# A change to a kernel

A Trainium2 kernel in Tile for eight cores. Each change is traced through the code before it is run; then its result is given, and at the end why.

## The inputs

From the reference program:

~~~python
D_MODEL = 1024
BATCH = 1
SEQ = 512
DEPTH = 2
GRID_W = 64
N_MIXERS = 4
GROUP_WIDTH = D_MODEL // N_MIXERS
HEAD_DIM = 64
Q_BLOCK = 128
EPS = 1e-6
NA_HEADS = GROUP_WIDTH // HEAD_DIM
NA_WIN_ROWS = 8
NA_WIN_COLS = 16
DIFF_HEADS = GROUP_WIDTH // HEAD_DIM
DIFF_QK_DIM = HEAD_DIM // 2
DIFF_V_DIM = HEAD_DIM
GQA_HEADS = GROUP_WIDTH // HEAD_DIM
GQA_KV_HEADS = GQA_HEADS // 2
ROPE_THETA = 10000.0
MLA_HEADS = GROUP_WIDTH // HEAD_DIM
MLA_Q_LORA = GROUP_WIDTH
MLA_KV_LORA = GROUP_WIDTH // 2
MLA_NOPE_DIM = HEAD_DIM
MLA_ROPE_DIM = HEAD_DIM // 2
MLA_V_DIM = HEAD_DIM
D_FF = -(-8 * D_MODEL // (3 * 256)) * 256
IN_SIZES = (
    NA_HEADS * HEAD_DIM, NA_HEADS * HEAD_DIM, NA_HEADS * HEAD_DIM,
    DIFF_HEADS * 2 * DIFF_QK_DIM, DIFF_HEADS * 2 * DIFF_QK_DIM, DIFF_HEADS * DIFF_V_DIM,
    GQA_HEADS * HEAD_DIM, GQA_KV_HEADS * HEAD_DIM, GQA_KV_HEADS * HEAD_DIM,
    MLA_Q_LORA, MLA_KV_LORA, MLA_ROPE_DIM,
)
IN_WIDTH = sum(IN_SIZES)
def setup_float32(seed: int = 0) -> dict:
    key = jax.random.key(0)
    ks = jax.random.split(key, 21)
    def normal(k, shape, scale):
        return scale * jax.random.normal(k, shape, jnp.float32)
    def gain(k, shape):
        return 1.0 + normal(k, shape, 0.05)
    return {
        "x": normal(ks[0], (BATCH, SEQ, D_MODEL), 1.0),
        "pre_mix_norm": gain(ks[1], (DEPTH, D_MODEL)),
        "w_in": normal(ks[2], (DEPTH, D_MODEL, IN_WIDTH), D_MODEL ** -0.5),
        "na_rel_bias": normal(ks[3], (DEPTH, NA_HEADS, 2 * NA_WIN_ROWS - 1, 2 * NA_WIN_COLS - 1), 0.1),
        "diff_lambda_q1": normal(ks[4], (DEPTH, DIFF_QK_DIM), 0.1),
        "diff_lambda_k1": normal(ks[5], (DEPTH, DIFF_QK_DIM), 0.1),
        "diff_lambda_q2": normal(ks[6], (DEPTH, DIFF_QK_DIM), 0.1),
        "diff_lambda_k2": normal(ks[7], (DEPTH, DIFF_QK_DIM), 0.1),
        "diff_subln": gain(ks[8], (DEPTH, DIFF_V_DIM)),
        "gqa_q_norm": gain(ks[9], (DEPTH, HEAD_DIM)),
        "gqa_k_norm": gain(ks[10], (DEPTH, HEAD_DIM)),
        "mla_q_norm": gain(ks[11], (DEPTH, MLA_Q_LORA)),
        "mla_kv_norm": gain(ks[12], (DEPTH, MLA_KV_LORA)),
        "mla_w_uq": normal(ks[13], (DEPTH, MLA_Q_LORA, MLA_HEADS * (MLA_NOPE_DIM + MLA_ROPE_DIM)), MLA_Q_LORA ** -0.5),
        "mla_w_ukv": normal(ks[14], (DEPTH, MLA_KV_LORA, MLA_HEADS * (MLA_NOPE_DIM + MLA_V_DIM)), MLA_KV_LORA ** -0.5),
        "w_o": normal(ks[15], (DEPTH, MIX_WIDTH, D_MODEL), MIX_WIDTH ** -0.5),
        "post_mix_norm": gain(ks[16], (DEPTH, D_MODEL)),
        "pre_ffn_norm": gain(ks[17], (DEPTH, D_MODEL)),
        "ffn_w_gate_up": normal(ks[18], (DEPTH, D_MODEL, 2 * D_FF), D_MODEL ** -0.5),
        "ffn_w_down": normal(ks[19], (DEPTH, D_FF, D_MODEL), D_FF ** -0.5),
        "post_ffn_norm": gain(ks[20], (DEPTH, D_MODEL)),
    }
def setup_float32(seed=0):
    import zlib
    import numpy as np
    out = dict(_drawn_inputs(seed))
    spreads = {}
    factors = {'na_rel_bias': 3.024,
     'diff_lambda_q2': 15.057,
     'gqa_q_norm': 8.0,
     'gqa_k_norm': 8.0,
     'mla_q_norm': 7.344,
     'mla_kv_norm': 4.343,
     'diff_lambda_q1': 2.822}
    for name, (base, spread) in spreads.items():
        noise = np.random.default_rng([zlib.crc32(name.encode()), seed]).standard_normal(out[name].shape)
        drawn = base * np.exp(spread * noise) if base else spread * noise
        out[name] = __import__('jax').numpy.asarray(drawn.astype(out[name].dtype))
    for name, factor in factors.items():
        out[name] = (out[name] * factor).astype(out[name].dtype)
    return out
def setup_inputs():
    return {k: jnp.asarray(v).astype(jnp.bfloat16) for k, v in setup_float32(0).items()}
~~~

## The kernel

This version passes the check below.

~~~python
import math
import numpy as np
import concourse.bass as bass
from concourse import mybir
ACTF = mybir.ActivationFunctionType
ALU = mybir.AluOpType
AX = mybir.AxisListType
BF = mybir.dt.bfloat16
F16 = mybir.dt.float16
F32 = mybir.dt.float32
RG = [list(range(8))]
EPS = 1e-6
NEG = -30000.0
L = 2
def input_shard_spec():
    r8 = ("core_a", "core_b", "hbm")
    return {
        "x": (None, r8, None),
        "na_rel_bias": (None, ("core_a", "core_b"), None, None),
    }
def _tables():
    t = np.arange(64)
    pf = np.zeros((8, 128, 1088), np.float16)
    pw = np.zeros((8, 128, 192), np.float32)
    kpos = np.arange(512)
    for r in range(8):
        h, g = divmod(r, 2)
        slope = 2.0 ** (-8.0 * (h + 1) / 4)
        q = np.arange(128)
        for i in range(2):
            qpos = 64 * (4 * i + q // 32) + 32 * g + q % 32
            pf[r, :, 512 * i : 512 * i + 512] = -slope * np.abs(qpos[:, None] - kpos[None, :])
        c = 32 * g + q % 32
        cs = np.clip(c - 8, 0, 48)
        cc = np.arange(64)
        ok = (cc[None, :] >= cs[:, None]) & (cc[None, :] < cs[:, None] + 16)
        pf[r, :, 1024:] = np.where(ok, 0.0, NEG)[::-1]
        inv = 10000.0 ** (-np.arange(0, 32, 2, dtype=np.float64) / 32)
        for half, pos in ((0, np.full(64, r)), (1, t)):
            ang = pos[:, None] * inv[None, :]
            co, si = np.cos(ang), np.sin(ang)
            b = 32 * half
            pw[r, 64:128, b : b + 32] = np.concatenate([co, co], 1)
            pw[r, 64:128, 64 + b : 96 + b] = np.concatenate([-si, si], 1)
        ang = (64 * r + t)[:, None] * inv[None, :]
        for b in (0, 64):
            pw[r, b : b + 64, 128:160] = np.concatenate([np.cos(ang), np.cos(ang)], 1)
            pw[r, b : b + 64, 160:192] = np.concatenate([-np.sin(ang), np.sin(ang)], 1)
    ident = np.eye(128)
    cf = np.concatenate([ident, ident[::-1], -ident], 1).astype(np.float16)
    pair = (np.arange(128)[:, None] % 64 == np.arange(128)[None, :] % 64).astype(np.float32)
    qsc = np.where(np.arange(128) < 64, 64.0**-0.5, 32.0**-0.5).astype(np.float32)[:, None]
    cw = np.concatenate([pair, qsc], 1)
    return dict(pf=pf, pw=pw, cf=cf, cw=cw)
def kernel(tc, ins, outs):
    nc = tc.nc
    out = outs[0]
    pid = nc.partition_id()
    T = {k: nc.inline_tensor(v, name="tab_" + k) for k, v in _tables().items()}
    zconst = nc.inline_tensor(np.zeros((2048,), mybir.dt.np(BF)), name="tab_zero")
    from contextlib import ExitStack
    es = ExitStack()
    with es:
        cp = es.enter_context(tc.sbuf_pool(name="const", bufs=1))
        wp = es.enter_context(tc.sbuf_pool(name="wts", bufs=1))
        w2p = es.enter_context(tc.sbuf_pool(name="wts2", bufs=2))
        sp = es.enter_context(tc.sbuf_pool(name="work", bufs=1))
        s2 = es.enter_context(tc.sbuf_pool(name="work2", bufs=2))
        s4 = es.enter_context(tc.sbuf_pool(name="work4", bufs=4))
        s6p = es.enter_context(tc.sbuf_pool(name="work6", bufs=6))
        pp = es.enter_context(tc.psum_pool(name="ps1", bufs=7))
        idle = es.enter_context(tc.psum_pool(name="ps_idle", bufs=1)).tile([128, 384], F32, name="idle")
        def one(shape, dt=F32):
            return pp.tile(shape, dt, name="one")
        def dep(a, b, sync):
            cls = mybir.DependencyClass.Sync if sync else mybir.DependencyClass.NoSync
            tc.add_manual_dep(a.ins, b.ins.name, mybir.DependencyInfo(cls, mybir.DependencyReason.DATA), reason="phase")
        def load(out, in_, gate=None, **kw):
            d = nc.sync.dma_start(out=out, in_=in_, **kw)
            if gate is not None:
                dep(d, gate, True)
            return d
        xb = cp.tile([128, 512], BF, name="xb")
        load(xb[:], ins["x"][0].rearrange("t (b c) -> b t c", b=2))
        def pload(out, in_):
            nc.gpsimd.dma_start(out=out, in_=in_)
        nrm = cp.tile([128, 4, L, 512], BF, name="nrm")
        lv = cp.tile([128, 4, L, 32], BF, name="lv")
        sb = cp.tile([128, L, 64], BF, name="sb")
        zs = nc.dram_tensor("zsrc", [2, 1024], BF)
        zf = nc.dram_tensor("zfix", [2, 640], BF)
        pload(zs[:, 0:160], zconst[0:320].rearrange("(l n) -> l n", l=2))
        pload(zs[:, 625:1024], zconst[0:798].rearrange("(l n) -> l n", l=2))
        pload(zs[:, 160 : 160 + 465], ins["na_rel_bias"][:, 0].rearrange("l a b -> l (a b)"))
        pload(zf[:, :], zs[:, bass.ds(96 - 32 * (pid % 2), 640)])
        bnr = cp.tile([32, L, 15, 64], BF, name="bnr")
        for l in range(L):
            pload(bnr[:, l], bass.AP(zf, 640 * l + 64 + 15 - 31, [[1, 32], [31, 15], [1, 64]]))
        for i, nm in enumerate(("diff_lambda_q1", "diff_lambda_k1", "diff_lambda_q2", "diff_lambda_k2")):
            pload(lv[:, i], bass.AP(ins[nm], 0, [[0, 128], [32, L], [1, 32]]))
        pload(sb[:], bass.AP(ins["diff_subln"], 0, [[0, 128], [64, L], [1, 64]]))
        def load_norm(i, nm, ls, eng):
            for k in range(ls.start, ls.stop):
                eng.dma_start(out=nrm[:, i, k, :], in_=bass.AP(ins[nm], 1024 * k, [[512, 2], [0, 64], [1, 512]]))
        def const(name, cols, dt, percore, eng):
            t = cp.tile([128, cols], dt, name="c_" + name)
            src = T[name]
            eng.dma_start(out=t[:], in_=src[bass.ds(pid, 1)].rearrange("z a b -> (z a) b") if percore else src[:, :])
            return t
        load_norm(0, "pre_mix_norm", slice(0, 1), nc.sync)
        cw = const("cw", 129, F32, False, nc.sync)
        cf = cp.tile([128, 384], F16, name="c_cf")
        pair = cw[:, 0:128]
        i16, rev = cf[:, 0:128], cf[:, 128:256]
        epsc = cp.tile([128, 2], F32, name="epsc")
        nc.vector.memset(epsc[:, 0:1], EPS)
        nc.vector.memset(epsc[:, 1:2], 4 * EPS)
        def load_in(l, part, gate=None):
            wi = ins["w_in"][l].rearrange("(k p) c -> p k c", p=128)
            cols, step, segs = {
                "w1": (1024, 4, ((0, 0, 512), (512, 768, 512))),
                "w2": (928, 2, ((0, 1536, 928),)),
                "w3": (512, 4, ((0, 512, 256), (256, 1280, 256))),
            }[part]
            t = wp.tile([128, 8, cols], BF, name=part)
            first = l == 0 and part == "w1"
            for a in range(0, 8, step):
                for d, s, n in segs:
                    load(t[:, a : a + step, d : d + n], wi[:, a : a + step, s : s + n], gate)
                    if first:
                        load(cf[:], T["cf"][:, :])
                        first = False
            return t
        def load_up(l, gate=None):
            uq = wp.tile([128, 2, 384], BF, name="uq")
            load(uq[:], ins["mla_w_uq"][l].rearrange("(k p) c -> p k c", p=128), gate)
            ukv = wp.tile([128, 512], BF, name="ukv")
            load(ukv[:], ins["mla_w_ukv"][l], gate)
            return uq, ukv
        def load_out(l):
            wo = wp.tile([128, 4, 2, 1024], BF, name="wo")
            wov = ins["w_o"][l].rearrange("(m h p) d -> m p h d", m=4, h=4)
            def part(k, j, gate):
                m = ((1, 0), (2, 3))[k][j]
                load(wo[64 * j : 64 * j + 64, :, k, :], wov[m], gate)
            return wo, part
        def load_gu(l, gate):
            gu = wp.tile([128, 8, 2, 352], BF, name="gu")
            gv = ins["ffn_w_gate_up"][l].rearrange("(k p) (u f) -> p k u f", p=128, u=2)
            for a in (0, 4):
                for u in range(2):
                    load(gu[:, a : a + 4, u, :], gv[:, a : a + 4, u, bass.ds(pid * 352, 352)], gate)
            return gu
        def load_dn(l, gate):
            wd = wp.tile([128, 3, 1024], BF, name="wd")
            dv = ins["ffn_w_down"][l].rearrange("(r f) d -> r f d", r=8)[bass.ds(pid, 1)].rearrange("r f d -> (r f) d")
            load(wd[:, 0:2, :], dv[0:256].rearrange("(t p) d -> p t d", p=128), gate)
            load(wd[0:96, 2, :], dv[256:352], gate)
            return wd
        win = {}
        state = {}
        win["w1", 0] = load_in(0, "w1")
        pw = const("pw", 192, F32, True, nc.sync)
        gc, gs, mc, msn = pw[64:128, 0:64], pw[64:128, 64:128], pw[:, 128:160], pw[:, 160:192]
        lnw = cp.tile([64, L, 384], BF, name="lnw")
        w6 = cp.tile([128, 2, L, 64], BF, name="w6")
        for i, nm in enumerate(("gqa_q_norm", "gqa_k_norm")):
            load(w6[64:128, i], bass.AP(ins[nm], 0, [[0, 64], [64, L], [1, 64]]))
        win["w2", 0] = load_in(0, "w2")
        load(lnw[:, :, 0:256], bass.AP(ins["mla_q_norm"], 0, [[0, 64], [256, L], [1, 256]]))
        load(lnw[:, :, 256:384], bass.AP(ins["mla_kv_norm"], 0, [[0, 64], [128, L], [1, 128]]))
        wup = {}
        pf = cp.tile([128, 1088], F16, name="c_pf")
        an = pf[:, 0:1024].rearrange("p (i k) -> p i k", i=2)
        mn = pf[:, 1024:1088]
        def load_late(gate):
            load(pf[:], T["pf"][bass.ds(pid, 1)].rearrange("z a b -> (z a) b"), gate)
            wup[0] = load_up(0, gate)
            win["w3", 0] = load_in(0, "w3", gate)
        def load_norms():
            load_norm(0, "pre_mix_norm", slice(1, 2), nc.sync)
            load_norm(1, "post_mix_norm", slice(0, 2), nc.sync)
            load_norm(2, "pre_ffn_norm", slice(0, 2), nc.sync)
            load_norm(3, "post_ffn_norm", slice(0, 2), nc.sync)
        ACT = {"last": nc.scalar.preload_act_table_set("natural_log_exp_and_others")}
        def act(*a, **k):
            i = nc.scalar.activation(*a, **k)
            return i
        def rstd(dst, src, scale, eps, bias=0.0):
            i = act(dst, src, ACTF.Ln, scale=scale, bias=eps)
            dep(i, ACT["last"], False)
            return act(dst, dst, ACTF.Exp, scale=-0.5, bias=bias)
        def rotary_tables(l):
            B = slice(64, 128)
            tc_l = cp.tile([128, 6, 64], F32, name=f"tcs{l}")
            ts_l = cp.tile([128, 6, 64], F32, name=f"tss{l}")
            for a, b, j in ((0, 4, 0), (4, 6, 1)):
                nc.vector.tensor_tensor(tc_l[B, a:b], gc.unsqueeze(1).to_broadcast([64, b - a, 64]),
                                        w6[B, j, l, :].unsqueeze(1).to_broadcast([64, b - a, 64]), op=ALU.mult)
                ws = s2.tile([128, 64], F32, name="ws")
                gv = gs.rearrange("p (b s e) -> p b s e", b=2, s=2)
                wv = w6[B, j, l, :].rearrange("p (b s e) -> p b s e", b=2, s=2)
                wsv = ws[B].rearrange("p (b s e) -> p b s e", b=2, s=2)
                for s in range(2):
                    nc.vector.tensor_tensor(wsv[:, :, s, :], gv[:, :, s, :], wv[:, :, 1 - s, :], op=ALU.mult)
                nc.vector.tensor_copy(ts_l[B, a:b], ws[B].unsqueeze(1).to_broadcast([64, b - a, 64]))
            state["rot", l] = tc_l, ts_l
        def bias_tables(l):
            bn_l = cp.tile([128, 2, 512], F16, name=f"bn{l}")
            ps = []
            for i in range(2):
                p = one([128, 512])
                for a in range(4):
                    d = 7 - 4 * i - a
                    rows = p[32 * a : 32 * a + 32, :].rearrange("p (r c) -> p r c", r=8)
                    nc.tensor.matmul(rows, rev[0:32, 96:128], bnr[:, l, d : d + 8, :], start=True, stop=False)
                    nc.tensor.matmul(rows, rev[0:32, 96:128], mn[0:32].unsqueeze(1).to_broadcast([32, 8, 64]),
                                     start=False, stop=True)
                ps.append(p)
            def copy():
                for i in range(2):
                    nc.scalar.copy(bn_l[:, i, :], ps[i][:])
                state["bias", l] = bn_l
            return copy
        def lambda_tables(l):
            lp = sp.tile([128, 2, 32], F32, name="lp")
            nc.vector.tensor_tensor(lp[:], lv[:, 0::2, l, :], lv[:, 1::2, l, :], op=ALU.mult)
            ls = sp.tile([128, 2], F32, name="lsum")
            nc.vector.tensor_reduce(ls[:], lp[:], axis=AX.X, op=ALU.add)
            le = sp.tile([128, 2], F32, name="le")
            act(le[:], ls[:], ACTF.Exp)
            linit = 0.8 - 0.6 * math.exp(-0.3 * l)
            nl = cp.tile([128, 1], F32, name=f"nlam{l}")
            nc.vector.scalar_tensor_tensor(nl[:], le[:, 1:2], -linit, le[:, 0:1], op0=ALU.add, op1=ALU.subtract)
            sl = cp.tile([128, 64], F32, name=f"sub{l}")
            nc.vector.tensor_scalar(sl[:], sb[:, l, :], 1.0 - linit, None, op0=ALU.mult)
            state["lam", l] = nl, sl
        turn = [0]
        def exchange(dst, src, **kw):
            turn[0] += 1
            with tc.collective(replica_groups=RG, shared_outs=[dst], sems=1, stream=turn[0] % 3) as cc:
                (recv,) = cc.sems
                inc = cc.remote_dma_broadcast_einops(dst, src, remote_sem=recv, **kw)
                return cc.wait_inc(recv, inc, acquire=[dst])
        def a2a(dst, src, pat, **sizes):
            return exchange(dst, src, rearrange=pat, sizes=sizes or None)
        def gather(dst, src, pat):
            return exchange(dst, src, repeat=pat)
        def warm(n):
            for _ in range(n):
                nc.tensor.matmul(idle[:], i16, cf[:], start=True, stop=True)
        def row_stat(parts):
            tot = one([128, 1])
            n = len(parts)
            sums = []
            def add(i):
                nc.tensor.matmul(tot[:], pair, sums[i][:], start=i == 0, stop=i == n - 1)
            for i, (src, cs, emit) in enumerate(parts):
                emit()
                if i:
                    add(i - 1)
                junk = sp.tile([128, 512], F16, name="junk")
                sums.append(s4.tile([128, 1], F32, name="ss"))
                act(junk[:, cs], src, ACTF.Square, accum_out=sums[i][:])
                yield i, src, cs
            add(n - 1)
            yield tot, None, None
        def to_T(z, r, fill):
            hn = sp.tile([128, 512], F16, name="hn", tag="hn")
            nc.vector.tensor_scalar(hn[:, 0:256], z[:, 0:256], r[:], None, op0=ALU.mult)
            act(hn[:, 256:512], z[:, 256:512], ACTF.Copy, scale=r[:])
            pt = one([128, 4, 2, 64], F16)
            for j in range(4):
                nc.tensor.transpose(pt[:, j].rearrange("p b t -> p (b t)"), hn[:, 128 * j : 128 * j + 128], i16)
            if fill:
                warm(2)
            hT = s2.tile([128, 2, 4, 64], F16, name="hT")
            nc.vector.tensor_copy(hT[:], pt[:].rearrange("p j b t -> p b j t"))
            return hT
        def norm_T(xcur, w):
            xw = s2.tile([128, 512], F32, name="xw", tag="xw")
            nc.vector.tensor_tensor(xw[:], xcur, w, op=ALU.mult)
            *_, (tot, _, _) = row_stat([(xcur, slice(0, 512), lambda: None)])
            r = s2.tile([128, 1], F32, name="rstd")
            rstd(r[:], tot[:], 1.0 / 1024, epsc[:, 0:1])
            sx = s2.tile([128, 1], F32, name="sx")
            nc.vector.tensor_scalar(sx[:], tot[:], 1.0 / 1024, None, op0=ALU.mult)
            return to_T(xw, r, False), sx
        def premul(xcur, wn):
            xwn = sp.tile([128, 512], F32, name="xwn", tag="xwn")
            nc.vector.tensor_tensor(xwn[:], xcur, wn, op=ALU.mult)
            return xwn
        def residual(parts, xcur, w, eps):
            yw = s2.tile([128, 512], F32, name="yw", tag="xw")
            for i, src, cs in row_stat(parts):
                if cs is not None:
                    nc.vector.tensor_tensor(yw[:, cs], src, w[:, cs], op=ALU.mult)
            r = s2.tile([128, 1], F32, name="rstd")
            rstd(r[:], i[:], 1.0 / 1024, eps)
            xn = sp.tile([128, 512], BF, name="xo", tag="hn")
            nc.vector.scalar_tensor_tensor(xn[:], yw[:], r[:], xcur, op0=ALU.mult, op1=ALU.add)
            return xn
        def residual_norm(parts, xcur, sx, w, wn, xwn, eps, fill):
            n = len(parts)
            bc = one([128, 2])
            yw = s2.tile([128, 512], F32, name="yw", tag="xw")
            yz = sp.tile([128, 512], F32, name="yz", tag="yz")
            r = s2.tile([128, 1], F32, name="rstd")
            sxe = s2.tile([128, 1], F32, name="sxe")
            nc.vector.tensor_scalar(sxe[:], sx[:], EPS, None, op0=ALU.add)
            b2 = [s4.tile([128, 2], F32, name="b2") for _ in parts]
            def moment(i, c, other):
                cs = parts[i][1]
                j = sp.tile([128, 512], F32, name="j2", tag=f"u{2 * c}")
                init = b2[i - 1][:, c : c + 1] if i else 0.0
                nc.vector.tensor_tensor_reduce(j[:, cs], yw[:, cs], other[:, cs], (2.0 - c) / 1024, init, ALU.mult, ALU.add,
                                               b2[i][:, c : c + 1])
            def first_square():
                j = sp.tile([128, 512], F32, name="j3", tag="u3")
                cs = parts[0][1]
                act(j[:, cs], yw[:, cs], ACTF.Square, scale=1.0 / 32, accum_out=b2[0][:, 1:2])
            def weighted(i):
                src, cs, _ = parts[i]
                nc.vector.tensor_tensor(yw[:, cs], src, w[:, cs], op=ALU.mult)
                if i < n - 1:
                    nc.gpsimd.tensor_tensor(yz[:, cs], yw[:, cs], wn[:, cs], op=ALU.mult)
            if n == 2:
                parts[0][2]()
                weighted(0)
                tot = one([128, 1])
                ss = [s4.tile([128, 1], F32, name="ss") for _ in parts]
                parts[1][2]()
                for i in (1, 0):
                    src, cs, _ = parts[i]
                    junk = sp.tile([128, 512], F16, name="junk")
                    act(junk[:, cs], src, ACTF.Square, accum_out=ss[i][:])
                    nc.tensor.matmul(tot[:], pair, ss[i][:], start=i == 1, stop=i == 0)
                weighted(1)
                first_square()
                rstd(r[:], tot[:], 1.0 / 1024, eps)
                for i in range(2):
                    moment(i, 0, xcur)
            else:
                for i, src, cs in row_stat(parts):
                    if cs is None:
                        break
                    if i == 1:
                        first_square()
                    weighted(i)
                    moment(i, 0, xcur)
                    if 0 < i < n - 1:
                        moment(i, 1, yw)
                warm(2)
                rstd(r[:], i[:], 1.0 / 1024, eps)
            moment(n - 1, 1, yw)
            nc.tensor.matmul(bc[:], pair, b2[n - 1][:], start=True, stop=True)
            cs = parts[-1][1]
            nc.vector.tensor_tensor(yz[:, cs], yw[:, cs], wn[:, cs], op=ALU.mult)
            warm(fill)
            t = s2.tile([128, 1], F32, name="tq")
            nc.vector.tensor_scalar(t[:], bc[:, 1:2], r[:], bc[:, 0:1], op0=ALU.mult, op1=ALU.add)
            r2 = s2.tile([128, 1], F32, name="rstd2")
            act(r2[:], t[:], ACTF.Ln, scale=r[:], bias=sxe[:])
            act(r2[:], r2[:], ACTF.Exp, scale=-0.5)
            z = sp.tile([128, 512], F32, name="z", tag="u1")
            for cs in (slice(256, 512), slice(0, 256)):
                nc.vector.scalar_tensor_tensor(z[:, cs], yz[:, cs], r[:], xwn[:, cs], op0=ALU.mult, op1=ALU.add)
            sn = s2.tile([128, 1], F32, name="sx")
            hT = to_T(z, r2, True)
            xn = s2.tile([128, 512], F32, name="xres", tag="xres")
            nc.vector.scalar_tensor_tensor(xn[:], yw[:], r[:], xcur, op0=ALU.mult, op1=ALU.add)
            nc.vector.tensor_scalar(sn[:], t[:], r[:], sx[:], op0=ALU.mult, op1=ALU.add)
            return xn, sn, hT
        def qv(t, pos):
            b = t.shape[2] // 32
            return t[:].rearrange("p r (a b) -> p r a b", b=b)[:, :, :, pos]
        def kv(t, pos):
            b = t.shape[2] // 64
            return t[:].rearrange("p r (a b) -> p r a b", b=b)[:, :, :, pos]
        snd_nd = cp.tile([64, 8, 256], F16, name="snd_nd")
        snd_gq = cp.tile([64, 8, 128], F16, name="snd_gq")
        snd_ml = cp.tile([96, 8, 128], F16, name="snd_ml")
        rq_nd = cp.tile([128, 8, 256], F16, name="rq_nd")
        rq_gq = cp.tile([128, 8, 128], F16, name="rq_gq")
        rq_ml = cp.tile([128, 8, 128], F16, name="rq_ml")
        nc.gpsimd.memset(rq_nd[64:128], 0.0)
        nc.gpsimd.memset(rq_gq[64:128], 0.0)
        nc.gpsimd.memset(rq_ml[96:128], 0.0)
        nc.vector.memset(qv(snd_nd, 2)[32:64], 0.0)
        nc.vector.memset(qv(snd_nd, 3)[0:32], 0.0)
        nc.vector.memset(qv(snd_nd, 7), 0.0)
        nc.vector.memset(qv(snd_gq, 3), 0.0)
        nc.vector.memset(qv(snd_ml, 3), 0.0)
        rv = []
        for m in range(2):
            t = cp.tile([128, 4, 130], F16, name=f"rv{m}")
            nc.vector.memset(t[:, :, 0:1], 1.0)
            nc.vector.memset(t[:, :, 129:130], 1.0)
            rv.append(t)
        snd_va = cp.tile([64, 8, 128], F16, name="snd_va")
        snd_vb = cp.tile([128, 8, 128], F16, name="snd_vb")
        VP = "R (p j) S f -> S (R p) j f"
        def pieces(cols, emit):
            res = []
            for i, n in enumerate(cols):
                t = one([128, n])
                res.append((t[:], slice(sum(cols[:i]), sum(cols[:i]) + n), lambda i=i, t=t: emit(i, t[:])))
            return res
        def layer(l, xcur, sx, hT, last):
            A, B = slice(0, 64), slice(64, 128)
            if l == 0:
                rotary_tables(0)
                lambda_tables(0)
            def proj(jobs, ks=range(8)):
                for k in ks:
                    lhs = hT[:, k // 4, k % 4, :]
                    for out_, wt, a, b in jobs:
                        nc.tensor.matmul(out_, lhs, wt[:, k, a:b], start=k == 0, stop=k == 7)
            def rep(ap, n):
                return ap.unsqueeze(2).to_broadcast([ap.shape[0], 4, 2, n])
            def hg_(ap):
                return ap.rearrange("p (h g) c -> p h g c", g=2)
            def split_q(ap):
                return ap.rearrange("p h (g t) -> p h g t", g=2)
            R2 = range(2)
            ob = sp.tile([128, 2, 256], F16, name="ob")
            ro = []
            wo, wo_part = load_out(l)
            def scores(rq, qp, kp, i):
                s = one([128, 512])
                qa = qv(rq, qp).rearrange("p r t -> p (r t)")
                mm = nc.tensor.matmul(s[:], qa[:, 128 * i : 128 * i + 128], kv(rq, kp).rearrange("p r t -> p (r t)"),
                                      start=True, stop=True)
                return s, mm
            def prob_max(s, bias):
                m = s4.tile([128, 1], F32, name="m")
                if bias is None:
                    nc.vector.tensor_reduce(m[:], s[:], axis=AX.X, op=ALU.max, negate=True)
                    return s, m, 1.0
                sb_ = s4.tile([128, 512], F32, name="sb_")
                nc.vector.tensor_tensor_reduce(sb_[:], s[:], bias, -1.0, 3.0e38, ALU.add, ALU.min, m[:])
                return sb_, m, -1.0
            def prob_exp(a, sums=None):
                src, m, sc = a
                p = s6p.tile([128, 512], F16, name="p")
                act(p[:], src[:], ACTF.Exp, bias=m[:], scale=sc, **({} if sums is None else dict(accum_out=sums)))
                return p
            def transposed(p):
                t = one([128, 4, 128], F16)
                pj = p[:].rearrange("p (n j) -> p n j", j=4)
                for j in range(4):
                    nc.tensor.transpose(t[:, j, :], pj[:, :, j], i16)
                return t
            last_copy = [None]
            def take(t, dve):
                e = s4.tile([128, 4, 128], F16, name="e")
                if dve:
                    nc.vector.tensor_copy(e[:], t[:])
                else:
                    last_copy[0] = nc.scalar.copy(e[:], t[:])
                return e
            def weigh(o, e, val):
                for j in range(4):
                    nc.tensor.matmul(o, e[:, j, :], val[:, j, :], start=j == 0, stop=j == 3)
            def send_o(k):
                tp = one([128, 2, 128], F16)
                for i in R2:
                    nc.tensor.transpose(tp[:, i, :], ob[:, i, 128 * k : 128 * k + 128], i16)
                ot = sp.tile([128, 8, 32], F16, name=f"ot{k}")
                nc.scalar.copy(ot[:], tp[:].rearrange("p i (r t) -> p (i r) t", r=4))
                rk = sp.tile([128, 8, 32], F16, name=f"ro{k}")
                a2a(rk[:], ot[:], "R p S f -> S p R f")
                ro.append(rk[:].rearrange("p (h g) t -> p h (g t)", g=2))
            def finish(o, col, lo):
                rl = s2.tile([128, 2], F32, name="rl")
                c = 0 if lo else 64
                nc.vector.reciprocal(rl[:].unsqueeze(2), o[:, :, c : c + 1])
                nc.vector.tensor_tensor(ob[:, :, col : col + 64], o[:, :, 1:65] if lo else o[:, :, 0:64],
                                        rl[:].unsqueeze(2).to_broadcast([128, 2, 64]), op=ALU.mult)
            v_na, v_df, v_gq, v_ml = rv[0][:, :, 0:65], rv[0][:, :, 65:129], rv[1][:, :, 0:65], rv[1][:, :, 65:130]
            p1 = one([128, 512])
            proj(((p1[A, :], win["w1", l], 0, 512), (p1[B, :], win["w1", l], 512, 1024)))
            qk1 = sp.tile([128, 512], F16, name="qk1", tag="hn")
            nc.scalar.copy(qk1[:], p1[:])
            p2a, p2b = one([128, 512]), one([128, 512])
            p2 = ((p2a[A, 0:416], win["w2", l], 512, 928), (p2b[B, :], win["w2", l], 0, 512))
            proj(p2, range(0, 4))
            ptq, ptk = one([64, 4, 128], F16), one([64, 4, 128], F16)
            for j in range(8):
                nc.tensor.transpose((ptk if j >= 4 else ptq)[:, j % 4, :], qk1[:, 64 * j : 64 * j + 64], i16)
            proj(p2, range(4, 8))
            p3 = one([128, 256])
            def p3j():
                return ((p3[A, :], win["w3", l], 0, 256), (p3[B, :], win["w3", l], 256, 512))
            if l > 0:
                proj(p3j())
            sc_na, sc_df = 64.0**-0.5, 32.0**-0.5
            act(hg_(qv(snd_nd, 2))[0:32], split_q(ptq[0:32, :, 64:128]), ACTF.Copy, scale=sc_df)
            act(hg_(qv(snd_nd, 3))[32:64], split_q(ptq[32:64, :, 64:128]), ACTF.Copy, scale=sc_df)
            act(hg_(qv(snd_nd, 6)), split_q(ptq[:, :, 0:64]), ACTF.Copy, scale=sc_na)
            nc.vector.tensor_copy(hg_(kv(snd_nd, 0)), rep(ptk[:, :, 64:128], 64))
            kd = nc.vector.tensor_copy(hg_(kv(snd_nd, 1)), rep(ptk[:, :, 0:64], 64))
            a2a(rq_nd[0:64], snd_nd[:], "R p S f -> S p R f")
            if l == 0:
                load_late(kd)
            sq = sp.tile([128, 384], F32, name="sq", tag="u3")
            r6 = sp.tile([128, 6], F32, name="r6")
            s6 = sp.tile([128, 6], F32, name="s6")
            act(sq[A, 0:256], p2a[A, 0:256], ACTF.Square, scale=1.0 / 16, accum_out=s6[A, 0:1])
            act(sq[A, 256:384], p2a[A, 256:384], ACTF.Square, scale=128.0**-0.5, accum_out=s6[A, 1:2])
            rstd(r6[A, 0:2], s6[A, 0:2], 1.0, epsc[A, 0:1])
            act(sq[B], p2b[B, 0:384], ACTF.Square, scale=0.125)
            tc_l, ts_l = state["rot", l]
            t1 = sp.tile([128, 6, 64], F32, name="t1", tag="u1")
            t2 = sp.tile([128, 6, 64], F32, name="t2", tag="u2")
            p2v = p2b[B, 0:384].rearrange("p (h d) -> p h d", d=64)
            xv = p2b[B, 0:384].rearrange("p (h b s e) -> p (h b) s e", b=2, s=2, e=16)
            sv2 = ts_l[B].rearrange("p h (b s e) -> p (h b) s e", b=2, s=2)
            tv = t2[B].rearrange("p h (b s e) -> p (h b) s e", b=2, s=2)
            cn = sp.tile([64, 384], F16, name="cn")
            for j, (a, b) in enumerate(((0, 256), (256, 384))):
                nc.vector.scalar_tensor_tensor(cn[:, a:b], p2a[A, a:b], r6[A, j : j + 1], lnw[:, l, a:b],
                                               op0=ALU.mult, op1=ALU.mult)
            ct_p = one([128, 3, 64], F16)
            for j in range(3):
                nc.tensor.transpose(ct_p[:, j, :], cn[:, 128 * j : 128 * j + 128], i16[A, A])
            nc.vector.tensor_reduce(s6[B], sq[B].rearrange("p (h d) -> p h d", d=64), axis=AX.X, op=ALU.add)
            rstd(r6[B], s6[B], 1.0, epsc[B, 0:1])
            ct = sp.tile([128, 3, 64], F16, name="ct")
            nc.vector.tensor_copy(ct[:], ct_p[:])
            nc.vector.tensor_tensor(t1[B], p2v, tc_l[B], op=ALU.mult)
            for s in R2:
                nc.vector.tensor_tensor(tv[:, :, s, :], xv[:, :, 1 - s, :], sv2[:, :, s, :], op=ALU.mult)
            nc.gpsimd.tensor_tensor(t1[B], t1[B], t2[B], op=ALU.add)
            kr = sp.tile([64, 32], F32, name="kr")
            k1 = sp.tile([64, 32], F32, name="k1")
            krs = sp.tile([64, 32], F16, name="krs")
            krp = sp.tile([64, 32], F32, name="krp")
            nc.scalar.copy(krp[:], p2a[A, 384:416])
            nc.gpsimd.tensor_tensor(k1[:], krp[:], mc[A, :], op=ALU.mult)
            for s in R2:
                nc.gpsimd.tensor_tensor(kr[:, 16 * s : 16 * s + 16], krp[:, 16 - 16 * s : 32 - 16 * s],
                                        msn[A, 16 * s : 16 * s + 16], op=ALU.mult)
            nc.gpsimd.tensor_tensor(krs[:], k1[:], kr[:], op=ALU.add)
            vg = sp.tile([128, 128], F16, name="vg")
            nc.scalar.copy(vg[B], p2b[B, 384:512])
            nc.gpsimd.tensor_copy(snd_vb[B, :, 0:64].rearrange("p (v q) c -> p v q c", q=4),
                                  vg[B].rearrange("p (v d) -> p v d", v=2).unsqueeze(2).to_broadcast([64, 2, 4, 64]))
            def copy_va():
                va = sp.tile([128, 256], F16, name="va")
                if l > 0:
                    nc.scalar.copy(va[:], p3[:])
                for m in R2:
                    dst = snd_va[:, :, 64 * m : 64 * m + 64].rearrange("p (h g) c -> p h g c", g=2)
                    rows = slice(64 * m, 64 * m + 64)
                    if l > 0:
                        nc.gpsimd.tensor_copy(dst, rep(va[rows, :].rearrange("p (h d) -> p h d", h=4), 64))
                    else:
                        vi = act(dst, rep(p3[rows, :].rearrange("p (h d) -> p h d", h=4), 64), ACTF.Copy)
                a2a(rv[0][:, :, 1:129], snd_va[:], VP, p=16)
                return vi if l == 0 else None
            if l > 0:
                copy_va()
            sd, pm = {}, {}
            for b in R2:
                sd[0, b], mm = scores(rq_nd, 2 + b, 0, 0)
                if b == 0:
                    if l == 0:
                        load_norms()
                    else:
                        wo_part(0, 0, mm)
                        wo_part(0, 1, mm)
                pm[0, b] = prob_max(sd[0, b], an[:, 0, :])
            uq, ukv = wup[l]
            ub, ua = one([128, 512]), one([128, 512])
            for k in R2:
                nc.tensor.matmul(ua[A, 0:384], ct[:, k, :], uq[:, k, :], start=k == 0, stop=k == 1)
            nc.tensor.matmul(ub[B, :], ct[:, 2, :], ukv[:], start=True, stop=True)
            uqv = ua[A, 0:384].rearrange("p (h d) -> p h d", h=4)
            ukvv = ub[B, :].rearrange("p (h d) -> p h d", h=4)
            gq = sp.tile([128, 6, 64], F16, name="gq")
            nc.vector.tensor_tensor(gq[B], t1[B], r6[B, :].unsqueeze(2).to_broadcast([64, 6, 64]), op=ALU.mult)
            mqk = sp.tile([128, 4, 128], F16, name="mqk")
            mq2 = sp.tile([64, 4, 96], F16, name="mq2")
            def rotate_q():
                q1 = sp.tile([64, 4, 32], F32, name="q1")
                q2 = sp.tile([64, 4, 32], F32, name="q2")
                nc.vector.tensor_tensor(q1[:], uqv[:, :, 64:96], mc[A, :].unsqueeze(1).to_broadcast([64, 4, 32]), op=ALU.mult)
                for s in R2:
                    nc.vector.tensor_tensor(q2[:, :, 16 * s : 16 * s + 16], uqv[:, :, 80 - 16 * s : 96 - 16 * s],
                                            msn[A, 16 * s : 16 * s + 16].unsqueeze(1).to_broadcast([64, 4, 16]), op=ALU.mult)
                nc.vector.tensor_tensor(mq2[:, :, 64:96], q1[:], q2[:], op=ALU.add)
            if l == 0:
                rotate_q()
            for b in R2:
                sd[1, b], _ = scores(rq_nd, 2 + b, 0, 1)
            pdf, suma, sumb = {}, s2.tile([128, 2], F32, name="suma"), s2.tile([128, 2], F32, name="sumb")
            for b in R2:
                pdf[0, b] = prob_exp(pm[0, b], (suma, sumb)[b][:, 0:1])
                pm[1, b] = prob_max(sd[1, b], an[:, 1, :])
            if l > 0:
                warm(3)
            else:
                bias_copy = bias_tables(0)
            gt_q, gt_k = one([64, 4, 64], F16), one([64, 2, 64], F16)
            for j in range(6):
                nc.tensor.transpose(gt_q[:, j, :] if j < 4 else gt_k[:, j - 4, :], gq[B, j, :], i16[B, B])
            nc.scalar.copy(mqk[B], ukvv)
            nc.scalar.copy(mq2[:, :, 0:64], uqv[:, :, 0:64])
            gi = act(hg_(qv(snd_gq, 1)), split_q(gt_q[:]), ACTF.Copy, scale=0.125)
            if l == 0:
                wo_part(0, 0, gi)
            nc.vector.tensor_copy(kv(snd_gq, 0).rearrange("p (v q) c -> p v q c", q=4),
                                  gt_k[:].unsqueeze(2).to_broadcast([64, 2, 4, 64]))
            a2a(rq_gq[0:64], snd_gq[:], "R p S f -> S p R f")
            if l == 0:
                bias_copy()
            for b in R2:
                pdf[1, b] = prob_exp(pm[1, b], (suma, sumb)[b][:, 1:2])
            nc.gpsimd.tensor_copy(snd_vb[B, :, 64:128].rearrange("p (h g) c -> p h g c", g=2), rep(mqk[B, :, 64:128], 64))
            if l > 0:
                rotate_q()
            sna = [scores(rq_nd, 6, 1, i)[0] for i in R2]
            if l > 0:
                warm(3)
            bn = state["bias", l]
            mna = [prob_max(sna[i], bn[:, i, :]) for i in R2] if l == 0 else None
            mt_q, mt_k = one([96, 4, 64], F16), one([96, 4, 64], F16)
            for j in range(4):
                nc.tensor.transpose(mt_k[0:64, j, :], mqk[B, j, 0:64], i16[B, B])
            for j in range(4):
                nc.tensor.transpose(mt_k[64:96, j, :], krs[:], i16[A, A])
            for j in range(4):
                nc.tensor.transpose(mt_q[:, j, :], mq2[:, j, :], i16[A, A])
            if l == 0:
                proj(p3j())
            nlam, sub = state["lam", l]
            td = []
            rlb = s2.tile([128, 2], F32, name="rlb")
            cc_ = s2.tile([128, 2], F32, name="cc_")
            def send_ml():
                act(hg_(qv(snd_ml, 1)), split_q(mt_q[:]), ACTF.Copy, scale=96.0**-0.5)
                nc.vector.tensor_copy(hg_(kv(snd_ml, 0)), rep(mt_k[:], 64))
                a2a(rq_ml[0:96], snd_ml[:], "R p S f -> S p R f")
            sg, ed, pna = [], [], []
            def score_gq():
                for i in R2:
                    s, mm = scores(rq_gq, 1, 0, i)
                    sg.append(s)
                    if i == 0 and l > 0:
                        wo_part(1, 0, mm)
                        wo_part(1, 1, mm)
            if l == 0:
                send_ml()
            nc.vector.reciprocal(rlb[:], sumb[:])
            nc.vector.scalar_tensor_tensor(cc_[:], suma[:], nlam[:], rlb[:], op0=ALU.mult, op1=ALU.mult)
            dgs = []
            for i in R2:
                dg = s2.tile([128, 128], F16, name="dg")
                nc.vector.tensor_scalar(dg[:], i16, cc_[:, i : i + 1], None, op0=ALU.mult)
                dgs.append(dg)
            if l == 0:
                pna.append(prob_exp(mna[0]))
                copy_va()
                a2a(rv[1][:, :, 1:129], snd_vb[B], VP, p=16)
                score_gq()
                pna.append(prob_exp(mna[1]))
            if l > 0:
                send_ml()
                a2a(rv[1][:, :, 1:129], snd_vb[B], VP, p=16)
                mna = [prob_max(sna[i], bn[:, i, :]) for i in R2]
            for i in R2:
                dg = dgs[i]
                t = one([128, 4, 128])
                for j in range(4):
                    for b, d in ((0, i16), (1, dg[:])):
                        nc.tensor.matmul(t[:, j, :], pdf[i, b][:].rearrange("p (n j) -> p n j", j=4)[:, :, j], d,
                                         start=b == 0, stop=b == 1)
                td.append(t)
            if l > 0:
                score_gq()
            for i in R2:
                ed.append(take(td[i], False))
                if l == 0 and i == 0:
                    for k, j in ((0, 1), (1, 0), (1, 1)):
                        wo_part(k, j, last_copy[0])
                if l > 0:
                    pna.append(prob_exp(mna[i]))
            mgq = [prob_max(s, None) for s in sg]
            od = one([128, 2, 64])
            for i in R2:
                weigh(od[:, i, :], ed[i], v_df)
            tna = [transposed(p) for p in pna]
            pgq = [prob_exp(a) for a in mgq]
            dq = sp.tile([128, 64], F32, name="dq")
            ds_ = sp.tile([128, 2], F32, name="ds_")
            dr = sp.tile([128, 2], F32, name="dr")
            rdf = sp.tile([128, 2], F32, name="rdf")
            nc.vector.reciprocal(rdf[:], suma[:])
            for i in R2:
                act(dq[:], od[:, i, :], ACTF.Square, scale=rdf[:, i : i + 1], accum_out=ds_[:, i : i + 1])
            rstd(dr[:], ds_[:], 1.0 / 64, epsc[:, 0:1])
            ena = [take(t, True) for t in tna]
            sm = [scores(rq_ml, 1, 0, i)[0] for i in R2]
            ona = one([128, 2, 65])
            for i in R2:
                weigh(ona[:, i, :], ena[i], v_na)
            mml = [prob_max(s, None) for s in sm]
            pml = [prob_exp(a) for a in mml]
            tgq = [transposed(p) for p in pgq]
            egq = [take(t, True) for t in tgq]
            ogq = one([128, 2, 65])
            for i in R2:
                weigh(ogq[:, i, :], egq[i], v_gq)
            nc.vector.tensor_tensor(dr[:], dr[:], rdf[:], op=ALU.mult)
            for i in R2:
                nc.vector.scalar_tensor_tensor(ob[:, i, 0:64], od[:, i, :], dr[:, i : i + 1], sub[:],
                                               op0=ALU.mult, op1=ALU.mult)
            finish(ona, 64, True)
            tml = [transposed(p) for p in pml]
            eml = [take(tml[i], i == 1) for i in R2]
            send_o(0)
            finish(ogq, 128, True)
            oml = one([128, 2, 65])
            for i in R2:
                weigh(oml[:, i, :], eml[i], v_ml)
            finish(oml, 192, False)
            ys = pieces((384, 128), lambda c, _: project(1, c))
            first = []
            def project(k, c):
                y, cs, _ = ys[c]
                for h in range(4):
                    for b in range(2):
                        mm = nc.tensor.matmul(y[64 * b : 64 * b + 64, :], ro[k][:, h, :],
                                              wo[:, h, k, 512 * b + cs.start : 512 * b + cs.stop],
                                              start=(k == 0 and h == 0), stop=(k == 1 and h == 3))
                        first.append(mm)
            send_o(1)
            project(0, 0)
            project(0, 1)
            if l > 0:
                warm(2)
            gu = load_gu(l, first[0])
            wd = load_dn(l, first[0])
            xwn = premul(xcur, nrm[:, 2, l, :])
            x1, s1, hs = residual_norm(ys, xcur, sx, nrm[:, 1, l, :], nrm[:, 2, l, :], xwn, epsc[:, 0:1], 6 if l else 4)
            nc.scalar.preload_act_table_set("exp_and_others")
            hg = {}
            hv = hs[:].rearrange("p b j t -> p (b j) t")
            for a, b in ((0, 2), (2, 5), (5, 8)):
                h = sp.tile([128, 8, b - a, 64], F16, name=f"hg{a}")
                gather(h[:].rearrange("p r k t -> p r (k t)"), hv[:, a:b].rearrange("p j t -> p (j t)"), "R p f -> S p R f")
                for k in range(a, b):
                    hg[k] = h[:, :, k - a, :]
            if not last:
                rotary_tables(l + 1)
                bias_tables(l + 1)()
                lambda_tables(l + 1)
            warm(4)
            ra = []
            for t in range(3):
                n = 128 if t < 2 else 96
                gT, uT = one([128, 512]), one([128, 512])
                for ks in ((range(0, 2), range(2, 5), range(5, 8)) if t == 0 else (range(8),)):
                    for ps, u_ in ((gT, 0), (uT, 1)):
                        for k in ks:
                            mm = nc.tensor.matmul(ps[0:n, :], gu[:, k, u_, 128 * t : 128 * t + n], hg[k],
                                                  start=k == 0, stop=k == 7)
                            if not last and t == 0 and u_ == 1 and k == 7:
                                for part in ("w1", "w2"):
                                    win[part, l + 1] = load_in(l + 1, part, mm)
                th = sp.tile([128, 512], F32, name="th", tag=f"u{t % 2}")
                ti = act(th[0:n, :], gT[0:n, :], ACTF.Tanh, scale=0.5)
                sg = sp.tile([128, 512], F32, name="sg", tag=f"u{2 + t % 2}")
                nc.vector.scalar_tensor_tensor(sg[0:n, :], th[0:n, :], 1.0, gT[0:n, :], op0=ALU.add, op1=ALU.mult)
                av = sp.tile([128, 8, 64], F16, name=f"av{t}")
                nc.vector.tensor_tensor(av[0:n].rearrange("p r t -> p (r t)"), sg[0:n, :], uT[0:n, :], op=ALU.mult)
                ra.append(av)
            nc.scalar.preload_act_table_set("natural_log_exp_and_others")
            if not last:
                xwn = premul(x1[:], nrm[:, 0, l + 1, :])
            cols = (256, 128, 128)
            rds = []
            pda = sp.tile([128, 4096], F16, name="pd", tag="pd")
            for c, n in enumerate(cols):
                col = sum(cols[:c])
                pd = pda[:, 8 * col : 8 * col + 8 * n].rearrange("p (r n) -> p r n", r=8)
                rd = sp.tile([128, 8, n], F16, name=f"rd{c}")
                groups = ((0, 2), (2, 4), (4, 6), (6, 8)) if c == 0 else ((0, 4), (4, 8)) if c == 1 else ((0, 4), (4, 6), (6, 8))
                ps = [one([128, b - a, n]) for a, b in groups]
                for ts in ((0, 1), (2,)) if c == 0 else ((0, 1, 2),):
                    for (ga, gb), p in zip(groups, ps):
                        for S in range(ga, gb):
                            for t in ts:
                                m = 128 if t < 2 else 96
                                for b in range(2):
                                    nc.tensor.matmul(p[64 * b : 64 * b + 64, S - ga, :], ra[t][0:m, S, :],
                                                     wd[0:m, t, 512 * b + col : 512 * b + col + n],
                                                     start=t == 0 and S == ga, stop=t == 2 and S == gb - 1)
                for q, ((ga, gb), p) in enumerate(zip(groups, ps)):
                    if q % 2 == (c == 1):
                        nc.scalar.copy(pd[:, ga:gb, :], p[:])
                    else:
                        nc.vector.tensor_copy(pd[:, ga:gb, :], p[:])
                a2a(rd[:], pd, "R p S f -> S p R f")
                rds.append(rd)
            def reduce(c, f):
                for R in range(8):
                    mm = nc.tensor.matmul(f, i16, rds[c][:, R, :], start=R == 0, stop=R == 7)
                if c == 2 and not last:
                    win["w3", l + 1] = load_in(l + 1, "w3", mm)
                    wup[l + 1] = load_up(l + 1, mm)
            fs = pieces(cols, reduce)
            if last:
                return residual(fs, x1[:], nrm[:, 3, l, :], epsc[:, 1:2])
            return residual_norm(fs, x1[:], s1, nrm[:, 3, l, :], nrm[:, 0, l + 1, :], xwn, epsc[:, 1:2], 8)
        E = mybir.EngineType
        with tc.manual_schedule(engines={E.PE, E.Activation, E.DVE}):
            hT, sx = norm_T(xb[:], nrm[:, 0, 0, :])
            x1, sx, hT = layer(0, xb[:], sx, hT, False)
            xo = layer(1, x1[:], sx, hT, True)
        og = sp.tile([128, 8, 512], BF, name="og", tag="pd")
        gather(og[:], xo[:], "R p f -> S p R f")
        ov = out[0].rearrange("(r t) (b d) -> b t r d", r=8, b=2)
        for b in range(2):
            nc.sync.dma_start(out=ov[b], in_=og[64 * b : 64 * b + 64])
~~~

## The check

Each version is built for the chip and then run in the instruction-level simulator with its race detector on. The run must end, and the outputs must be finite and agree with the reference within bounds. A version can fail by a data race, a semaphore race, a deadlock, NaN or inf, wrong values, a read of memory that it has not written, or a refusal by the build. The simulator fills memory that was never written with NaN and refuses most reads of bytes that still belong to an earlier tile. Tile gives a tile its slot at its first write; tiles of one tag take their slots in the order in which the code first writes them, while other ready work may be reordered; a deadlock over slots is found when the kernel is built.

## Change 1, to the kernel above

~~~diff
--- before.py
+++ after.py
@@ -2,6 +2,7 @@
 import numpy as np
 import concourse.bass as bass
 from concourse import mybir
+from concourse.libnrt import PhysicalAddress, get_dma_mask_from_physical, logical_to_physical_core_id
 ACTF = mybir.ActivationFunctionType
 ALU = mybir.AluOpType
 AX = mybir.AxisListType
@@ -820,7 +821,22 @@
             x1, sx, hT = layer(0, xb[:], sx, hT, False)
             xo = layer(1, x1[:], sx, hT, True)
         og = sp.tile([128, 8, 512], BF, name="og", tag="pd")
-        gather(og[:], xo[:], "R p f -> S p R f")
+        with tc.collective(replica_groups=RG, shared_outs=[og[:]], sems=1, stream=2) as cc:
+            (recv,) = cc.sems
+            for arm in tc.SwitchCoreId([E.Pool]):
+                rank = arm.logical % 8
+                def phys(r):
+                    return logical_to_physical_core_id(arm.logical - rank + r, arm.node_id_4)
+                if rank:
+                    dst = PhysicalAddress.from_phys(phys(0), node_id=arm.node_id_4)
+                    cc.remote_dma(og[:, bass.ds(rank, 1), :].rearrange("p r d -> p (r d)"), xo[:], remote_sem=recv,
+                                  pid=dst.pnc, routing_id=dst.rid,
+                                  dma_engine_mask=get_dma_mask_from_physical(phys(rank), phys(0)))
+                else:
+                    cc.wait_entry_barrier(synchronizes=[og[:]])
+                    n = sum(get_dma_mask_from_physical(phys(r), phys(0)).bit_count() for r in range(1, 8))
+                    cc.wait_inc(recv, n, acquire=[og[:]])
         ov = out[0].rearrange("(r t) (b d) -> b t r d", r=8, b=2)
+        nc.sync.dma_start(out=out[0, 0:64].rearrange("t (b d) -> b t d", b=2), in_=xo[:])
         for b in range(2):
-            nc.sync.dma_start(out=ov[b], in_=og[64 * b : 64 * b + 64])
+            nc.sync.dma_start(out=ov[b, :, 1:8], in_=og[64 * b : 64 * b + 64, 1:8])
~~~

### Trace

1. The diff, hunk by hunk.
   - The import adds `PhysicalAddress`, `get_dma_mask_from_physical` and `logical_to_physical_core_id`.
   - The final `gather` into `og` (`sp`, tag "pd", one buffer) becomes a hand-written collective: one semaphore `recv`, stream 2, and a switch over core ids on Pool.
   - Ranks 1 to 7 issue `cc.remote_dma` towards rank 0. Rank 0 takes `wait_entry_barrier` and then `wait_inc(recv, n, acquire=[og[:]])`.
   - A new output DMA writes `out[0, 0:64]` from `xo`.
   - The two old output DMAs shrink to ranks 1:8 of `og`.

2. Names. All three imported names are used, and `E` is set by `E = mybir.EngineType` before the switch. `rank`, `phys` and `dst` are Python values made inside each arm, so `phys` is called while its own arm's `rank` holds. The bodies of the imported helpers are left out. Nothing printed contradicts the calls, so this place shows no fault.

3. Shapes of the remote DMA. `og[:, bass.ds(rank, 1), :]` is [128, 1, 512] and is rearranged to [128, 512] BF. `xo` is the tile `xn` from `residual`, also [128, 512] BF. For rank 1 the slice is bytes 1024 to 2047 of each partition, for rank 4 bytes 4096 to 5119, and for rank 7 bytes 7168 to 8191. The seven landings are disjoint and stay inside the 8192-byte row. Dtypes match, so there is no cast.

4. Shapes of the output DMAs. `out[0, 0:64].rearrange("t (b d) -> b t d", b=2)` is [2, 64, 512] against `xo` at [128, 512], with partition = 64b + t. The opening load of `xb` pairs a [2, 64, 512] view with a [128, 512] tile in the same layout. `ov[b, :, 1:8]` is [64, 7, 512], and `og[64 * b : 64 * b + 64, 1:8]` is [64, 7, 512]. Rows 0 to 63 come from `xo` and rows 64 to 511 from `og`, so no output byte is written twice on a core. On rank 0, `xo` is rank 0's own 64 tokens, which belong in rows 0:64. The layout is right there.

5. Is `xo` overwritten before it is read? It uses tag "hn" with one buffer. The earlier "hn" writers (`hn`, `qk1`) come before it, and nothing under that tag is written after `residual`. The remote DMA and the new output DMA only read it. Two readers do not conflict.

6. The semaphore on rank 0. Seven senders each raise `recv` over the engines in their mask, and `n` adds `bit_count` of that mask over r = 1 to 7 with the same two arguments, `phys(r), phys(0)`. If each engine in the mask posts one increment, as the Trainium skill states for the engines taking part in a DMA, then `n` is met only when all seven transfers have landed. A partial `n` does not arise, because the wait is for the whole sum. No printed line lets another transfer raise this `recv`. The library's exact increment rule is left out.

7. The stream number. Each layer makes 13 exchanges: 7 for the mixers, 3 gathers and 3 FFN returns. Two layers make 26. The removed gather was the 27th, on stream 27 % 3 = 0. The new collective sits on stream 2, where exchange 26 (26 % 3 = 2) also ran. That sharing carries no stated conflict.

8. May a sender write rank 0's slot before rank 0 is done with `pda`? `og` and `pda` share tag "pd", both 8192 bytes per partition: 4096 fp16 against 8 × 512 BF. Rank 0 still needs `pda` until its last FFN exchange has sent. The collective names `shared_outs=[og[:]]`, and rank 0 calls `wait_entry_barrier(synchronizes=[og[:]])`. Sender arms show no such call, and whether `cc.remote_dma` waits for readiness internally is left out. No finding can rest on it.

9. What does `og` hold on ranks 1 to 7? Taking rank 1: its arm runs only `cc.remote_dma(..., pid=dst.pnc, routing_id=dst.rid, ...)` with `dst = PhysicalAddress.from_phys(phys(0), ...)`, so the bytes land in rank 0's `og`. No arm targets rank 1, because every `dst` is built from `phys(0)`. Rank 4 and rank 7 run the same way. The removed `gather` was a broadcast, and it filled `og` on all eight cores. So on seven cores no byte of the local `og` is ever written.

10. Do those cores read it? `nc.sync.dma_start(out=ov[b, :, 1:8], in_=og[64 * b : 64 * b + 64, 1:8])` stands outside the switch, so every core runs it. On rank 1 it reads bytes 1024 to 8191 of each partition in the "pd" slot. Their last writers are the copies `nc.scalar.copy(pd[:, ga:gb, :], p[:])` and `nc.vector.tensor_copy(...)` of layer 1, into the earlier tile `pda`. These are fp16 FFN partial products belonging to another tile.

11. Does a line close step 10? `acquire=[og[:]]` is reached only in the `else` arm, on rank 0. The build may count the remote DMA as a write of `og` and so give it the slot, but on the seven senders the bytes still belong to `pda`. The simulator refuses a read of such bytes. If only rank 0's output were compared, the read would still be executed on the other cores. Even without a refusal, their `out` rows 64 to 511 would hold foreign bytes.

12. Weighing. The unwritten read on ranks 1 to 7 happens on every schedule and is met at the final output DMA. Missing readiness in the sender arms is only possible and lies in unseen code. Wrong values would come later, and only if the read were let through. The doubt left is whether the collective's declaration of `og` as a shared output counts as written on every core. The forecast is a refused read of another tile's data.

Verdict before the run: it reads memory that it has not written, or goes out of bounds (chance of passing: 25 in 100).

### Result

The version read memory that it had not written, or went out of bounds.

~~~text
concourse.bass_interp.WorkerFailure: Worker process crashed during simulation: 2 (exit code 1), 3 (exit code 1), 4 (exit code 1), 5 (exit code 1), 6 (exit code 1), 7 (exit code 1)
Worker 2 raised RuntimeError: Attempt to read data for sbuf tensor og_2056 (id: 324) accessed memory that's potentially conflicting with
- pd_1828 (line 785, id: 311)
(The other workers' errors are in this exception's `raised`, and on stderr.)
~~~

## Trying a fix

Steps 9 to 11 found this fault. Worker 2, like workers 3 to 7, runs the unguarded final DMA; og_2056 is the local `og`, and pd_1828 is the "pd" tile `pda` whose bytes remain there. The read belongs only in rank 0's arm, issued from Pool.

~~~diff
--- before.py
+++ after.py
@@ -822,4 +822,5 @@
             xo = layer(1, x1[:], sx, hT, True)
         og = sp.tile([128, 8, 512], BF, name="og", tag="pd")
+        ov = out[0].rearrange("(r t) (b d) -> b t r d", r=8, b=2)
         with tc.collective(replica_groups=RG, shared_outs=[og[:]], sems=1, stream=2) as cc:
             (recv,) = cc.sems
@@ -837,6 +838,5 @@
                     n = sum(get_dma_mask_from_physical(phys(r), phys(0)).bit_count() for r in range(1, 8))
                     cc.wait_inc(recv, n, acquire=[og[:]])
-        ov = out[0].rearrange("(r t) (b d) -> b t r d", r=8, b=2)
+                    for b in range(2):
+                        nc.gpsimd.dma_start(out=ov[b, :, 1:8], in_=og[64 * b : 64 * b + 64, 1:8])
         nc.sync.dma_start(out=out[0, 0:64].rearrange("t (b d) -> b t d", b=2), in_=xo[:])
-        for b in range(2):
-            nc.sync.dma_start(out=ov[b, :, 1:8], in_=og[64 * b : 64 * b + 64, 1:8])
~~~

Ranks 1 to 7 no longer read `og`, while rank 0 reads only the seven received slices after its arm's count. Pool issues those DMAs because the switch covers Pool alone. Rows 64 to 511 of the other cores' outputs stay unwritten, which passes only if rank 0's output is what counts. Semaphore counts or slot readiness hidden by the first error may still fail, as may an ordinary DMA inside the collective. Chance of passing: 66 in 100.

The patched version passed the check.

The run confirms that the senders' read was the fault and that an output DMA in rank 0's arm after `wait_inc` is accepted (not run on a chip). The patch cures it; the two DMAs now go out from Pool instead of `nc.sync`. Rows 64 to 511 of `out` stay unwritten on ranks 1 to 7. The pass shows that the check does not need those rows from ranks 1 to 7. The `xo` DMA still puts each sender's own tokens in rows 0 to 63 there. It could move into the same arm if Pool issued it, which was not tried.

## Why change 1 failed

The deciding rule is that most reads of bytes which still belong to an earlier tile are refused, this output DMA's among them; it comes from the stated check. Before the change, the `gather` was a push to all eight cores and filled `og` on each of them, so the unguarded output DMAs were legal everywhere. On a chip (not run) the failing version would put stale `pda` bytes in the senders' `out`, while rank 0 assembles the full result; whether that harms depends on whose output is used, which is not printed. The patched version passed with those rows unwritten on the senders, so the check takes them from rank 0 at most.

The trace in hindsight. The forecast was right, and by the real cause, found in steps 9 and 10. Step 7 holds on a recount: the mixers make `rq_nd`, `rq_gq`, `rq_ml`, two `rv` and two `send_o`, which is 7; with 3 gathers and 3 FFN returns that is 13 a layer. Step 6 left the increment rule to an unseen library, and step 8 left sender readiness open. The patched version keeps `n` and the senders' arm and passes, so neither failed in that run, though it tested neither alone. The failing run settles step 12's doubt: declaring `og` in `shared_outs` did not count as written on the senders that the message names, workers 2 to 7. Worker 8 runs the same read by the code but is not in the printed list, and nothing printed says why.

To carry over. When a broadcast to all cores is replaced by sends to one core, check every later read of the destination that all cores still execute, and who writes those bytes locally on the cores that only send.
